# A change to a kernel

A Trainium2 kernel in raw Bass. Each change is traced through the code before it is run; then its result is given, and at the end why.

## The inputs

From the reference program:

~~~python
D_MODEL = 1024
BATCH = 1
SEQ = 1024
DEPTH = 1
DEC_BATCH = 8
DEC_SEQ = 1
PAST_LEN = 2048
PAGE_SIZE = 128
NSA_HEADS = 8
NSA_KV_HEADS = 2
NSA_HPG = NSA_HEADS // NSA_KV_HEADS
HEAD_DIM = 64
CMP_LEN = 32
CMP_STRIDE = 16
CMP_RATIO = CMP_LEN // CMP_STRIDE
CMP_HIDDEN = 256
SEL_BLOCK = 64
SEL_TOPK = 16
WINDOW = 512
Q_BLOCK = 128
SEL_BIG = 1e9
HG_HEADS = 4
HG_DK = 128
HG_DV = 128
HG_CHUNK = 64
REL_BUCKETS = 32
REL_MAX_DIST = 4096
D_FF = ((8 * D_MODEL // 3 + 127) // 128) * 128
CONV_W = 3
DN_ALPHA = (2.0 * DEPTH) ** 0.25
DN_BETA = (8.0 * DEPTH) ** -0.25
LN_EPS = 1e-5
NSA_QW = NSA_HEADS * HEAD_DIM
NSA_KVW = NSA_KV_HEADS * HEAD_DIM
HG_KW = HG_HEADS * HG_DK
HG_VW = HG_HEADS * HG_DV
IN_SIZES = (NSA_QW,) + (NSA_KVW,) * 6 + (3 * NSA_HEADS, HG_KW, HG_KW, HG_VW, HG_VW, 2 * D_MODEL)
D_IN = sum(IN_SIZES)
kernel_name = "nsa_hgrn2_parallel_deepnorm_adaln_step"
~~~

The reference program's inputs, by name, type and shape:

~~~text
x_prompt: float32 [1, 1024, 1024]
x_sample: float32 [8, 1, 1024]
cache_cmp_k: float32 [1, 160, 128, 2, 64]
cache_cmp_v: float32 [1, 160, 128, 2, 64]
cache_sel_k: float32 [1, 160, 128, 2, 64]
cache_sel_v: float32 [1, 160, 128, 2, 64]
cache_win_k: float32 [1, 8, 512, 2, 64]
cache_win_v: float32 [1, 8, 512, 2, 64]
state_hgrn: float32 [1, 8, 4, 128, 128]
state_ffn_conv: float32 [1, 8, 2, 2816]
page_table: int32 [8, 16]
c_prompt: float32 [1, 1024]
c_sample: float32 [8, 1024]
rel_table: float32 [32, 8]
hg_lower_bounds: float32 [2, 512]
w_ada: float32 [1, 1024, 6144]
b_ada: float32 [1, 6144]
w_in: float32 [1, 1024, 5400]
cmp_w1: float32 [1, 2, 2048, 256]
cmp_b1: float32 [1, 2, 256]
cmp_w2: float32 [1, 2, 256, 64]
cmp_b2: float32 [1, 2, 64]
cmp_pe: float32 [1, 2, 32, 64]
w_nsa_o: float32 [1, 512, 1024]
hg_norm_w: float32 [1, 128]
w_hg_o: float32 [1, 512, 1024]
w_out: float32 [1, 1024, 1024]
ln1_g: float32 [1, 1024]
ln1_b: float32 [1, 1024]
w_up: float32 [1, 1024, 2816]
w_gate: float32 [1, 1024, 2816]
conv_w: float32 [1, 3, 2816]
conv_b: float32 [1, 2816]
w_down: float32 [1, 2816, 1024]
ln2_g: float32 [1, 1024]
ln2_b: float32 [1, 1024]
~~~

## The kernel

This version passes the check below. Parts that the changes do not touch are left out, as marked.

~~~python
from contextlib import ExitStack
import math
import numpy as np
import concourse.bass as bass
from concourse import mybir
ALU = mybir.AluOpType
ACT = mybir.ActivationFunctionType
AX = mybir.AxisListType
F32 = mybir.dt.float32
F32R = mybir.dt.float32r
I32 = mybir.dt.int32
U32 = mybir.dt.uint32
P = 128
D = 1024
KD = D // P
L = 1024
NT = L // P
NB = 8
T = L + NB
# ... lines 20 to 22 left out
GD = KV * HD
STRIDE, CLEN = 16, 32
# ... lines 25 to 57 left out
def constants():
    c = {}
    c["c_ident"] = np.eye(P, dtype=np.float32)
    full = np.arange(R_TOEP) - (P - 1)
    win = np.arange(R_WTOEP) - (P - 1)
    c["c_oh_prompt"] = onehot(np.concatenate([buckets(full), np.where(win >= WIN, BUCKETS, buckets(win))]))
    tok = (np.arange(STRIDE)[:, None] + STRIDE * np.arange(CH)[None, :]).reshape(-1)
    wtok = (np.arange(4)[:, None] + 4 * np.arange(P)[None, :]).reshape(-1)
    dw = WIN - wtok
    ends = np.arange(NCD) * STRIDE + CLEN - 1
    c["c_oh_dec"] = onehot(np.concatenate([
        buckets(PAST - tok), np.where(dw >= WIN, BUCKETS, buckets(dw)), buckets(PAST - ends), buckets(np.zeros(1, int))]))
    bs, ss = np.arange(NCD) * STRIDE, np.arange(PAST // SELB) * SELB
    c["c_blkmap"] = ((bs[:, None] < ss[None, :] + SELB) & (bs[:, None] + CLEN > ss[None, :])).astype(np.float32)
    row = np.arange(NB * HEADS)
    c["c_samegroup"] = (row[:, None] // HPG == row[None, :] // HPG).astype(np.float32)
    c["c_seqof"] = (row[:, None] // HEADS == np.arange(NB)[None, :]).astype(np.float32)
    c["c_seqof_t"] = np.ascontiguousarray(c["c_seqof"].T)
    c["c_headof"] = (row[:, None] % HEADS == np.arange(HEADS)[None, :]).astype(np.float32)
    s, t = np.arange(P)[:, None], np.arange(P)[None, :]
    lev = [(s // (2 * h) == t // (2 * h)) & (s % (2 * h) < h) & (t % (2 * h) >= h) for h in (64, 32, 16, 8, 4, 2, 1)]
    lev = [lev[0] | lev[1] | lev[2]] + lev[3:] + [s == t]
    c["c_levels"] = np.stack(lev, 1).astype(np.int32)
    free = np.arange(PAST // SELB - 2)
    c["c_earlier"] = (free[None, :] < free[:, None]).astype(np.float32).reshape(1, -1)
    c["c_pagepart"] = np.stack([(np.arange(P) // 8 == j) for j in range(16)], 1).astype(np.float32).T.copy()
    c["c_chunkpart"] = (np.arange(P) % 8).astype(np.float32)[:, None]
    c["c_groupsum"] = (np.arange(P)[:, None] % 32 == np.arange(NB + 1)[None, :]).astype(np.float32)
    c["c_prompt_row"] = np.stack([(np.arange(NB + 1) == NB)] * P, 1).astype(np.float32)
    return c
def build(nc, a, o):
# ... lines 89 to 100 left out
    def sb(where, name, shape, dt=F32, side=None):
        return where.enter_context(nc.sbuf_tensor(name, shape, dt, side=side))
    with ExitStack() as ctx:
        PS = ctx.enter_context(nc.psum_tensor("PS", [P, 8, 512], F32))
# ... lines 105 to 113 left out
        m["x1"] = nc.dram_tensor("x1_rows", [T, D], F32)
# ... lines 115 to 179 left out
        def low(name, shape, offset, dt=F32):
            return nc.alloc_sbuf_tensor_at(name, shape, dt, offset=low0 + offset)
# ... lines 182 to 184 left out
        ff = {x: sem("fu_" + x) for x in ("mm_done", "hi_done", "lo_done")}
# ... lines 186 to 202 left out
def modulation_and_norm(nc, a, o, m, PS, sem):
    ident, adaT, hTh, hTl, epsc, cT, bT, gsum = (m[x] for x in ("ident", "adaT", "hTh", "hTl", "epsc", "cT", "bT", "gsum"))
    w_dram = a["w_ada"][0].rearrange("(k p) n -> p k n", p=P)
    consts_in, c_in, x_in = sem("m_consts_in"), sem("m_c_in"), [sem("m_x_in0"), sem("m_x_in1")]
# ... lines 207 to 213 left out
    with ExitStack() as st:
        def sb(name, shape, dt=F32):
            return st.enter_context(nc.sbuf_tensor(name, shape, dt))
# ... lines 217 to 229 left out
        def _(sp):
# ... lines 231 to 233 left out
            sp.dma_start(c[0:NB, :], a["c_sample"][:, :]).then_inc(c_in, 16)
            sp.dma_start(c[NB:NB + 1, :], a["c_prompt"][:, :]).then_inc(c_in, 16)
# ... lines 236 to 289 left out
        def _(act):
            act.wait_ge(c_in, 32)
# ... lines 292 to 302 left out
            for pair in range(2):
                row_copy(2 * pair)
                row_copy(2 * pair + 1)
                act.wait_ge(mods_ready, pair + 1)
# ... lines 307 to 312 left out
        def _(v):
# ... lines 314 to 339 left out
            def mods(pair):
                v.wait_ge(rowT_done, 2 * pair + 2)
# ... lines 342 to 347 left out
                v.wait_ge(mods_ready, pair + 1)
# ... lines 349 to 374 left out
class SplitWeights:
    def __init__(self, nc, st, sem, name, width, placed=None):
        if placed is None:
            self.raw = st.enter_context(nc.sbuf_tensor(name + "_raw", [P, 2, 4, width], F32))
# ... lines 379 to 388 left out
    def high(self, act, u, landed, free=None, cols=256):
        if free is not None:
            act.wait_ge(*free)
        for s in range(2):
            act.wait_ge(self.raw_in[s], landed)
            act.activation(r32(self.hi[:, u % 2, 4 * s:4 * s + 4, 0:cols]), self.raw[:, s, :, 0:cols], ACT.Copy).then_inc(self.hi_done, 1)
    def low(self, pool, u, landed, cols=256):
        for s in range(2):
            pool.wait_ge(self.hi_done, 2 * u + s + 1)
            pool.wait_ge(self.raw_in[s], landed)
            k = slice(4 * s, 4 * s + 4)
            pool.tensor_tensor(r32(self.lo[:, u % 2, k, 0:cols]), self.raw[:, s, :, 0:cols], self.hi[:, u % 2, k, 0:cols],
                               ALU.subtract).then_inc(self.lo_done, 1)
# ... lines 402 to 409 left out
def products(pe, PS, events, weights, mm_done, even_read, odd_read, h_in=()):
    unit = -1
    for e, (u, left, right, rows, cols) in enumerate(events):
# ... lines 413 to 419 left out
        product(pe, PS[0:rows, e % 8, 0:cols], left, right, KD).then_inc(mm_done, 1)
# ... lines 421 to 425 left out
def project_attention(nc, a, o, m, PS, sem):
    kv, qT, ksT, kwT, bg, ident = (m[x] for x in ("kv", "qT", "ksT", "kwT", "bg", "ident"))
    w_dram = a["w_in"][0].rearrange("(k p) n -> p k n", p=P)
    mm_done, spilled = sem("pa_mm_done"), sem("pa_spilled")
    even_read, odd_read, kT_done, kT_read, stored = (sem("pa_" + x) for x in ("even_read", "odd_read", "kT_done", "kT_read", "stored"))
    with ExitStack() as st:
# ... lines 432 to 449 left out
        def _(sp):
            for u, (z0, cols) in enumerate(units):
                for s in range(2):
# ... lines 453 to 459 left out
                    else:
                        sp.dma_start(weights.raw[:, s, :, 0:cols], w_dram[:, 4 * s:4 * s + 4, z0:z0 + cols]).then_inc(weights.raw_in[s], 16)
# ... lines 462 to 499 left out
        def read(eng, e, done):
            eng.wait_ge(mm_done, e + 1)
# ... lines 502 to 538 left out
def compress(nc, a, o, m, PS, sem):
# ... lines 540 to 553 left out
    RING = 4
# ... lines 555 to 561 left out
    with ExitStack() as st:
        def sb(name, shape, dt=F32):
            return st.enter_context(nc.sbuf_tensor(name, shape, dt))
        raw = sb("raw", [P, RING, STRIDE * GD])
# ... lines 566 to 625 left out
        def _(pool):
            pool.wait_ge(idx_ready, 2)
            def load(n):
                which, b = loads[n]
                if b is None:
                    src = o[("cmp_k_p", "cmp_v_p")[which]][0, 0].rearrange("(c s) g d -> c (s g d)", s=STRIDE)
                    pool.dma_start(raw[0:NCP + 1, n % RING, :], src).then_inc(raw_in[n % RING], 16)
# ... lines 633 to 661 left out
        def chunk_transposes(pe, n):
            pe.wait_ge(raw_in[n % RING], landed[n])
            c = NCP + 1 if loads[n][1] is None else CH
            for q in range(4):
                G = 4 * n + q
# ... lines 667 to 674 left out
        def _(pe):
# ... lines 676 to 695 left out
            def layer1(u):
                which, pr, mine = units[u]
# ... lines 698 to 701 left out
                pe.wait_ge(d1_done, mine[-1] + 1)
                pe.wait_ge(d2_done, mine[-1] + 1)
# ... lines 704 to 724 left out
            def layer2(u):
                which, pr, mine = units[u]
# ... lines 727 to 772 left out
        def read_chunks(eng, odd, done):
            for n in range(SEL0):
# ... lines 775 to 779 left out
                for half in range(2):
                    G = 4 * n + 2 * half + odd
# ... lines 782 to 829 left out
        def _(v):
# ... lines 831 to 881 left out
            def out(u):
                which, pr, mine = units[u]
# ... lines 884 to 922 left out
def decode_attention(nc, a, o, m, PS, sem):
# ... lines 924 to 926 left out
    NF = PAST // SELB - 2
# ... lines 928 to 941 left out
    with ExitStack() as st:
        def sb(name, shape, dt=F32):
            return st.enter_context(nc.sbuf_tensor(name, shape, dt))
# ... lines 945 to 958 left out
        earlier = sb("earlier", [R, NF * NF])
        S = sb("S_sel", [R, PAST + 1])
# ... lines 961 to 970 left out
        I = sb("imp_group", [R, PAST // SELB])
        G = sb("rank_gt", [R, NF, NF])
# ... lines 973 to 1121 left out
        def _(v):
# ... lines 1123 to 1158 left out
            mine = I[:, 1:NF + 1].unsqueeze(2).to_broadcast([R, NF, NF])
# ... lines 1160 to 1208 left out
def prompt_attention(nc, a, o, m, PS, sem):
# ... lines 1210 to 1220 left out
    for n, (j, i) in enumerate(steps):
        for g in range(KV):
            first.append(len(groups))
            mine = tiles(i)
# ... lines 1225 to 1233 left out
    w_in, w_high, w_low = (sem("pt_w_" + x) for x in ("in", "high", "low"))
    toep_in, h_in = [sem("pt_toep_in0"), sem("pt_toep_in1")], sem("pt_h_in")
    with ExitStack() as st:
        def sb(name, shape, dt=F32):
            return st.enter_context(nc.sbuf_tensor(name, shape, dt))
# ... lines 1239 to 1246 left out
        S = sb("scores", [P, 2, KV, SW])
# ... lines 1248 to 1269 left out
        def _(pool):
# ... lines 1271 to 1277 left out
            for n in range(NS):
# ... lines 1279 to 1285 left out
                if n == NT * (HPG - 1) + 3:
                    pool.wait_ge(w_high, 1)
                    pool.wait_ge(w_in, 16)
                    pool.tensor_tensor(r32(w_lo[:, :, :]), w_raw[:, :, :], w_hi[:, :, :], ALU.subtract).then_inc(w_low, 1)
# ... lines 1290 to 1292 left out
        def _(pe):
# ... lines 1294 to 1340 left out
            def values(n):
                i = steps[n][1]
                G = first[KV * (n + 1)]
# ... lines 1344 to 1347 left out
                mine = tiles(i)
# ... lines 1349 to 1369 left out
        def copy_groups(eng, n, g, odd, done):
            for G in range(first[KV * n + g], first[KV * n + g + 1]):
                if G % 2 != odd:
                    continue
                at, mine = groups[G]
# ... lines 1375 to 1386 left out
        def _(act):
# ... lines 1388 to 1403 left out
            for n in range(NS):
# ... lines 1405 to 1413 left out
                if n == NT * (HPG - 1) + 2:
                    act.wait_ge(w_in, 16)
                    act.activation(r32(w_hi[:, :, :]), w_raw[:, :, :], ACT.Copy).then_inc(w_high, 1)
        @block.vector
        def _(v):
# ... lines 1419 to 1454 left out
            def outputs(n):
                v.wait_ge(pv_done, n + 1)
                G = first[KV * (n + 1)]
# ... lines 1458 to 1480 left out
def project_hgrn(nc, a, o, m, PS, sem, at, keep):
# ... lines 1482 to 1484 left out
    mm_done, even_read, odd_read, lb_in, lb_mm, lb_ready, lb_exp, dve, sig_done, f_ready, ln_done = (sem("ph_" + x) for x in (
        "mm_done", "even_read", "odd_read", "lb_in", "lb_mm", "lb_ready", "lb_exp", "dve", "sig_done", "f_ready", "ln_done"))
    with ExitStack() as st:
# ... lines 1488 to 1512 left out
        def _(sp):
            sp.dma_start(lbR[:, :], a["hg_lower_bounds"].rearrange("l (h p) -> (l h) p", p=P)).then_inc(lb_in, 16)
            for u in range(1, len(units)):
                for s in range(2):
                    weights.room(sp, 2 * (u - 1) + s)
                    sp.dma_start(weights.raw[:, s, :, 0:width[u]], w_dram[:, 4 * s:4 * s + 4, units[u]:units[u] + width[u]])\
                        .then_inc(weights.raw_in[s], 16)
        @block.tensor
        def _(pe):
# ... lines 1522 to 1527 left out
            def low_pass(e):
# ... lines 1529 to 1531 left out
                last.then_inc(mm_done, 1)
# ... lines 1533 to 1548 left out
            for e in range(6, NEV):
# ... lines 1550 to 1555 left out
                product(pe, PS[0:rows, e % 8, 0:cols], left, right, KD).then_inc(mm_done, 1)
        @block.scalar
        def _(act):
# ... lines 1559 to 1562 left out
            for u in range(len(units)):
                for e in range(NEV):
                    if events[e][0] == u and e % 2 == 0:
                        act.wait_ge(mm_done, e + 1)
                        r, cols = events[e][3:]
                        act.activation(dst[e], PS[0:r, e % 8, 0:cols], ACT.Copy).then_inc(even_read, 1)
                if 1 <= u and u + 2 < len(units):
                    weights.high(act, u + 1, 16 * (u + 2), (mm_done, ends[u]))
# ... lines 1571 to 1580 left out
        def _(pool):
            for n in range(3):
                c = slice(W3 * n, W3 * n + W3)
# ... lines 1584 to 1589 left out
        def _(v):
# ... lines 1591 to 1604 left out
            for e in range(1, NEV, 2):
                v.wait_ge(mm_done, e + 1)
# ... lines 1607 to 1627 left out
def hgrn_and_merge(nc, a, o, m, PS, sem, at):
    ident, iv, ss, qh, kk, lf, fd, qd, kd, eend, S, epsc, ohT = (m[x] for x in (
        "ident", "iv", "ss", "qh", "kk", "lf", "fd", "qd", "kd", "eend", "state", "epsc", "ohT"))
    G, G1, oh, ol, branch = m["mix"], m["G1"], m["hTh"], m["h_low"], (m["oT"], m["ohT"])
# ... lines 1632 to 1642 left out
    h_rest, gate_done, gate_read = (sem("mg_" + x) for x in ("h_rest", "mm_done", "read"))
    o_hi, o_low, mm_done, first, second, mixed = (sem("mx_" + x) for x in ("o_hi", "o_low", "mm_done", "first", "second", "mixed"))
# ... lines 1645 to 1648 left out
    with ExitStack() as st:
# ... lines 1650 to 1666 left out
        RING = 6
# ... lines 1668 to 1689 left out
        def _(sp):
# ... lines 1691 to 1693 left out
            def gate_weights(u):
                for x in range(2):
                    weights.room(sp, 2 * u + x)
                    z = Z_MERGE + 256 * u
                    sp.dma_start(weights.raw[:, x], w_dram[:, 4 * x:4 * x + 4, z:z + 256]).then_inc(weights.raw_in[x], 16)
# ... lines 1699 to 1727 left out
            for u in range(NG, NU):
                c = slice(256 * (u - NG), 256 * (u - NG) + 256)
                weights.room(sp, 2 * u)
                for g in range(KV):
                    sp.dma_start(weights.raw[HD * g:HD * g + HD, 0], nsa[g][:, :, c]).then_inc(weights.raw_in[0], 16)
                weights.room(sp, 2 * u + 1)
                for x in range(2):
                    sp.dma_start(weights.raw[:, 1, 2 * x:2 * x + 2], hg[:, 2 * x:2 * x + 2, c]).then_inc(weights.raw_in[1], 16)
                if u == NG + 1:
                    sp.wait_ge(o_low, 6)
                    for i in range(4):
                        k = slice(2 * i, 2 * i + 2)
# ... lines 1740 to 1779 left out
        def _(pe):
            def chunk(h, c):
                vcols = slice(DV * h, DV * h + DV)
# ... lines 1783 to 1796 left out
            def gate(e, passes):
                u, j, n = gates[e]
                w, x = of_w(weights, u, P * j, P), of_h(m, W3 * n, W3)
                for p in passes:
# ... lines 1801 to 1805 left out
            for h in range(HH + 1):
                for w in range(9):
                    if h < HH:
# ... lines 1809 to 1819 left out
                        for c in range(NT):
                            cc = slice(P * c, P * c + P)
                            out = PS[:, 2 * (U % 2) + c // 4, P * (c % 4):P * (c % 4) + P]
                            if w < 3:
                                half = 64 >> w
                                for b in range(1 << w):
                                    r = slice(2 * half * b, 2 * half * b + half)
# ... lines 1827 to 1899 left out
            for e, (u, j, n, b) in enumerate(events):
# ... lines 1901 to 1911 left out
                c, w = slice(W3 * n, W3 * n + W3), of_w(weights, NG + u, P * j, P)
                product(pe, PS[:, e % 8, 0:W3], lambda k: w(4 * b + k), lambda k: (oh[:, 4 * b + k, c], ol[:, 4 * b + k, c]), 4)\
                    .then_inc(mm_done, 1)
        @block.scalar
        def _(act):
# ... lines 1917 to 1963 left out
            def split(n):
                c = slice(W3 * n, W3 * n + W3)
# ... lines 1966 to 1970 left out
            for e, (u, j, n) in enumerate(gates):
# ... lines 1972 to 2000 left out
            for u in range(NG, NU - 2):
                weights.high(act, u + 2, landed(u + 2), (mm_done, 12 * (u - NG + 1)))
# ... lines 2003 to 2007 left out
        def _(v):
# ... lines 2009 to 2117 left out
            for n in range(3):
                c = slice(W3 * n, W3 * n + W3)
# ... lines 2120 to 2124 left out
            for e, (u, j, n, b) in enumerate(events):
                d = (G1 if b else G)[:, 2 * u + j, W3 * n:W3 * n + W3]
                v.wait_ge(mm_done, e + 1)
# ... lines 2128 to 2131 left out
                    v.wait_ge(second, e // 2 + 1)
                    v.tensor_tensor(g, g, d, ALU.add).then_inc(mixed, 1)
def output_projection(nc, a, o, m, PS, sem, low):
    ident, adaT, mix, epsc, x1, h2h, h2l, w_high, w_low = (m[x] for x in ("ident", "adaT", "mix", "epsc", "x1", "h2h", "h2l", "w_high", "w_low"))
# ... lines 2136 to 2148 stand in the diff
    LO, HI = slice(0, 512), slice(512, D)
    with ExitStack() as st:
        y = low("x1_sb", [P, 3, D], 33024)
        z = low("x1_norm", [P, D], 45312)
        h2 = low("h2_tile", [P, 2, KD, P], 49408)
        gB = low("gate_all", [P, D], 57600)
        gr = low("gate_rows", [NB + 1, D], 61696)
# ... lines 2156 to 2158 left out
        one = low("prompt_row", [NB + 1, P], 140576)
        st6 = low("stats1", [P, 2, 2, 6], 141088)
        mv = low("mv1", [P, 2, 2], 141184)
        sd = low("sd1", [P, 2], 141216)
# ... lines 2163 to 2169 stand in the diff
            return slice(P * seq[s], P * seq[s] + rows[s])
        def pair(s):
            return 2 * ((s + 1) % 2)
        def modulated(s):
            return (h2[:, s % 2, :, 0:rows[s]], h2h[:, :, cols(s)], h2l[:, :, cols(s)])
        @block.sync
        def _(sp):
            def load(s):
                t = seq[s]
# ... lines 2179 to 2183 left out
            def store(s):
                t = seq[s]
                sp.wait_ge(scaled, s + 1)
                if s == LASTS:
                    sp.wait_ge(high_scaled, 2)
                sp.dma_start(x1[P * t:P * t + rows[s], :], y[0:rows[s], s % 3, :]).then_inc(x1_out[s % 3], 16)
            sp.dma_start(one[:, :], a["c_prompt_row"][:, :]).then_inc(one_in, 16)
            sp.dma_start(old[:, :], a["state_ffn_conv"][0].rearrange("b j f -> (b j) f")).then_inc(k_in, 16)
            sp.dma_start(cwR[0:3 * FT, :], a["conv_w"][0].rearrange("j (f p) -> (j f) p", p=P)).then_inc(k_in, 16)
            sp.dma_start(cwR[3 * FT:4 * FT, :], a["conv_b"][0].rearrange("(f p) -> f p", p=P)).then_inc(k_in, 16)
            for s in range(3):
# ... lines 2195 to 2202 stand in the diff
                store(s)
                if s + 3 < len(seq):
                    load(s + 3)
            for q in range(3):
                sp.wait_ge(x1_out[q], 16 * 3)
        @block.tensor
        def _(pe):
            for k in range(KD):
                last = pe.transpose(PS[0:NB + 1, 4 + k // 4, P * (k % 4):P * (k % 4) + P], adaT[:, 2 * KD + k, :], ident[:, :])
            last.then_inc(gr_mm, 1)
            def passes(s, k, c):
                (hi, lo), (wh, wl) = (x[:, k, cols(s)] for x in (h2h, h2l)), (x[k][:, c] for x in (w_high, w_low))
                return ((hi, wh), (hi, wl), (lo, wh))
            def quarter_rows(s, quarter):
# ... lines 2217 to 2223 stand in the diff
            def gate_row():
                pe.wait_ge(one_in, 16)
                pe.wait_ge(gr_read, 1)
                for half in range(2):
                    last = pe.matmul(PS[:, 6 + half, :], one[:, :], gr[:, 512 * half:512 * half + 512], start=True, stop=True)
                last.then_inc(gb_mm, 1)
            def constants(part):
                if part == 0:
                    pe.wait_ge(k_in, 16 * 3)
                    pe.transpose(PS[:, 4, 0:4 * FT], cwR[:, :], ident[0:4 * FT, 0:4 * FT])
                for f in range(FT // 2 * part, FT // 2 * part + FT // 2):
                    last = pe.transpose(PS[:, 5, 2 * NB * f:2 * NB * f + 2 * NB], old[:, P * f:P * f + P], ident[0:2 * NB, 0:2 * NB])
# ... lines 2236 to 2247 stand in the diff
                pe.wait_ge(norm2_done, s + 1)
                if s >= 2:
                    pe.wait_ge(h2_done, s - 1)
                    if s - 2 == LASTS:
                        pe.wait_ge(h2_half, 1)
                for k in range(KD):
                    out = PS[:, 4 + pair(s) + k // 4, P * (k % 4):P * (k % 4) + r] if s != DEC else PS[:, 4 + pair(s), NB * k:NB * k + NB]
                    last = pe.transpose(out, z[0:r, P * k:P * k + P], ident[0:r, 0:r])
                last.then_inc(tr_done, 1)
# ... lines 2257 to 2263 stand in the diff
                        last = pe.matmul(PS[:, 2 * n + kind, 0:T // 3], r32(wt[:, kind, k, :]), r32(ht[:, k, hc]), start=k + i == 0, stop=k == KD - 1 and i == 2)
                last.then_inc(ff["mm_done"], 1)
            for s in range(len(seq)):
                if s >= 2:
# ... lines 2268 to 2281 stand in the diff
                if s == 2:
                    pe.wait_ge(gb_read, 1)
                if s == 3:
                    pe.wait_ge(k_read, 2)
                if s >= 2:
                    transpose(s - 2)
                quarter_rows(s, 3).then_inc(mm_done, 1)
            pe.wait_ge(res_done, LASTS)
            first_feed(0, 0)
            transpose(LASTS - 1)
            pe.wait_ge(res_done, LASTS + 1)
            first_feed(1, 0)
            first_feed(0, 1)
            transpose(LASTS)
            first_feed(1, 1)
        @block.scalar
        def _(act):
            def split_high(s, k):
                act.activation(h2h[:, k, cols(s)].bitcast(F32R), mix[:, k, cols(s)], ACT.Copy).then_inc(mix_hi, 1)
            def deviation(s, sd_, mv_, stat, std):
                r, b = rows[s], s % 2
                act.wait_ge(stat, s + 1)
                act.activation(sd_[0:r, b:b + 1], mv_[0:r, b, 1:2], ACT.Sqrt, bias=epsc[0:r, :]).then_inc(std, 1)
            def modulate(s):
# ... lines 2306 to 2312 stand in the diff
            def high(s):
                act.wait_ge(h2_done, s + 1)
                if s == LASTS:
                    act.wait_ge(h2_half, 1)
                full, hi, lo = modulated(s)
                act.activation(hi.bitcast(F32R), full, ACT.Copy).then_inc(h2_hi, 1)
            def feed_high(kind):
                act.wait_ge(ff["raw_in"][kind], 16)
# ... lines 2321 to 2327 stand in the diff
                    deviation(s - 1, sdb, mvb, stat2_done, std2_done)
                    modulate(s - 2)
                    deviation(s, sd, mv, stat_done, std_done)
                    high(s - 2)
                    continue
                deviation(s, sd, mv, stat_done, std_done)
                if s >= 2 and s - 2 != DEC:
# ... lines 2335 to 2341 left out
            modulate(LASTS - 1)
            deviation(LASTS, sdb, mvb, stat2_done, std2_done)
            high(LASTS - 1)
            modulate(LASTS)
            high(LASTS)
        @block.gpsimd
        def _(pool):
            def lower(s):
                full, hi, lo = modulated(s)
                pool.wait_ge(h2_hi, s + 1)
                pool.tensor_tensor(lo.bitcast(F32R), full, hi, ALU.subtract).then_inc(h2_lo, 1)
            def feed_low(kind):
                pool.wait_ge(ff["hi_done"], kind + 1)
                pool.wait_ge(ff["raw_in"][kind], 16)
                pool.tensor_tensor(r32(wgl[:, kind, :, :]), raw[:, kind, :].rearrange("p (k n) -> p k n", k=KD), wgh[:, kind, :, :], ALU.subtract)\
                    .then_inc(ff["lo_done"], 1)
            pool.wait_ge(c_in, 32)
            for s in range(len(seq)):
                if s == LASTS:
                    lower(s - 2)
                r = rows[s]
                c = slice(0, D) if s < LASTS else LO
# ... lines 2364 to 2367 left out
                if s >= 2 and s < LASTS:
# ... lines 2369 to 2371 left out
            lower(LASTS - 1)
        @block.vector
        def _(v):
            own = Count(v, dve)
# ... lines 2376 to 2391 stand in the diff
            def statistics(src, s6, mv_, stat):
                for half in range(2):
                    own(v.bn_stats(s6[:, half, :], src[:, 512 * half:512 * half + 512]))
                own.wait()
                v.bn_aggr(mv_, s6).then_inc(stat, 1)
            def normalize(dst, src, mv_, sd_, std, n):
                v.wait_ge(std, n)
                own.then(v.reciprocal(sd_, sd_))
# ... lines 2400 to 2423 stand in the diff
                statistics(yt, st6[0:r, b], mv[0:r, b], stat_done)
                normalize(yt, yt, mv[0:r, b], sd[0:r, b:b + 1], std_done, s + 1).then_inc(norm_done, 1)
            def second_norm(s):
                r, b = rows[s], s % 2
                yt = y[0:r, s % 3, :]
                v.wait_ge(scaled, s + 1)
                statistics(yt, st6b[0:r, b], mvb[0:r, b], stat2_done)
                if s:
                    v.wait_ge(tr_done, s)
                else:
                    v.wait_ge(k_mm, 1)
                normalize(z[0:r, :], yt, mvb[0:r, b], sdb[0:r, b:b + 1], std2_done, s + 1).then_inc(norm2_done, 1)
            for s in range(LASTS):
                if s == DEC + 3:
                    modulate_decode()
                residual_norm(s)
                if s == 0:
                    v.wait_ge(k_mm, 1)
                    v.tensor_copy(cw[:, :], PS[:, 4, 0:4 * FT]).then_inc(k_read, 1)
                    v.tensor_copy(oldT[:, :, :, :].rearrange("p f b j -> p (f b j)"), PS[:, 5, 0:16 * FT]).then_inc(k_read, 1)
                if s:
                    second_norm(s - 1)
            second_norm(LASTS - 1)
            residual_norm(LASTS)
            yt = y[:, LASTS % 3, :]
            v.wait_ge(norm_done, LASTS + 1)
            v.tensor_tensor(yt[:, HI], yt[:, HI], g1[:, HI], ALU.mult).then_inc(high_scaled, 1)
            v.wait_ge(high_scaled, 1)
            v.tensor_tensor(yt[:, HI], yt[:, HI], b1[:, HI], ALU.add).then_inc(high_scaled, 1)
            v.wait_ge(high_scaled, 2)
            second_norm(LASTS)
# ... lines 2455 to 2461 stand in the diff
            full, hi, lo = modulated(s)
            v.wait_ge(h2_hi, s + 1)
            v.wait_ge(h2_half, 1)
            v.tensor_tensor(lo.bitcast(F32R), full, hi, ALU.subtract).then_inc(low_last, 1)
def ffn(nc, a, o, m, PS, sem, low):
    ident, adaT, epsc, x1, h2h, h2l = (m[x] for x in ("ident", "adaT", "epsc", "x1", "h2h", "h2l"))
    RAW, GRP, AR = 3, 3, 4
    raw_in, mm_done, hi_done, lo_done = (m["ff_sems"][x] for x in ("raw_in", "mm_done", "hi_done", "lo_done"))
# ... lines 2470 to 2473 left out
    LO, HI = slice(0, 512), slice(512, D)
    (c_in, c_mm, c_read, dve, up_read, conv_done, gelu_done, gate_read, act_hi, act_lo, new_read, new_stored,
     acc_read, g2_in, b2_in, stat_done, std_done, rec_done, norm_done, scaled, pool_own, last_read) = (
        sem("fu_" + x) for x in ("c_in", "c_mm", "c_read", "dve", "up_read", "conv_done", "gelu_done", "gate_read",
                                 "act_hi", "act_lo", "new_read", "stored", "acc_read", "g2_in", "b2_in",
                                 "stat_done", "std_done", "rec_done", "norm_done", "scaled", "pool_own", "last_read"))
    up_dram, gate_dram = (a[x][0].rearrange("(k p) n -> p k n", p=P) for x in ("w_up", "w_gate"))
# ... lines 2481 to 2483 left out
    rows = [slice(0, P)] * NT + [slice(64, 64 + NB)]
# ... lines 2485 to 2488 left out
    unit = {u: n for n, u in enumerate(units)}
# ... lines 2490 to 2492 left out
    group_of = {f: g for g, fs in enumerate(groups) for f in fs}
# ... lines 2494 to 2507 left out
    BANKS, DQ = 7, 256
    before = [("up", 0, 0), ("gate", 0, 0), ("up", 0, 1), ("gate", 0, 1)]
    outputs = before + [(kind, x, n) for kind, x in order for n in range(pieces[kind]) if (kind, x, n) not in before]
    at = {out: e for e, out in enumerate(outputs)}
    with ExitStack() as st:
        def sb(name, shape, dt=F32):
            return st.enter_context(nc.sbuf_tensor(name, shape, dt))
        raw, wgh, wgl, cw, oldT = (m[x] for x in ("ff_raw", "ff_wh", "ff_wl", "ff_cw", "ff_old"))
# ... lines 2516 to 2518 left out
        gB = low("gate_prompt_f", [P, D], 94464)
# ... lines 2520 to 2527 left out
        gr, newR = y[0:NB + 1, NT, :], y[32:32 + NB, NT, 0:4 * P]
        lastR = up[0:2 * FT, 0:P]
        one = low("prompt_row_f", [NB + 1, P], 77952 + 4 * T * (AR - 1))
        DR = slice(64, 64 + NB)
        drow, grow, ydec = cv[DR, 0:D], up[DR, 0:D], y[DR, NT, :]
        g2, b2 = raw[:, unit["gate", FT - 1] % RAW, :], raw[:, unit["down", FT - 2] % RAW, :]
# ... lines 2534 to 2546 left out
                eng.wait_ge(lo_done, n + 1)
        @block.sync
        def _(sp):
# ... lines 2550 to 2556 stand in the diff
                    sp.dma_start(ydec, x1[L:T, :]).then_inc(x_in, 16)
                if n >= RAW:
                    raw_free(sp, n - RAW)
                if kind == "down":
                    sp.dma_start(raw[:, n % RAW, :], down_dram[:, f, :]).then_inc(raw_in[n % RAW], 16)
                else:
                    src = (up_dram if kind == "up" else gate_dram)[:, :, P * f:P * f + P]
                    sp.dma_start(raw[:, n % RAW, :].rearrange("p (k n) -> p k n", k=KD), src).then_inc(raw_in[n % RAW], 16)
# ... lines 2565 to 2575 left out
            for n, t in enumerate(tiles):
# ... lines 2577 to 2587 left out
        def _(pe):
# ... lines 2589 to 2607 left out
            for kind, x in order:
                if kind in ("up", "gate"):
                    pe.wait_ge(lo_done, unit[kind, x] + 1)
                    s = int(kind == "gate")
                    for n, (t0, cols) in enumerate(TP):
# ... lines 2613 to 2616 left out
                        for k in range(KD):
                            for i, (wt, ht) in enumerate(((wgh, h2h), (wgh, h2l), (wgl, h2h))):
                                last = pe.matmul(PS[:, e % BANKS, 0:cols], r(wt[:, s, k, :]), r(ht[:, k, t0:t0 + cols]),
                                                 start=k + i == 0, stop=k == KD - 1 and i == 2)
                        last.then_inc(mm_done, 1)
                elif kind == "new":
# ... lines 2623 to 2627 left out
                    last.then_inc(mm_done, 1)
                elif kind == "last":
# ... lines 2630 to 2632 left out
                    pe.transpose(PS[0:2 * FT, e % BANKS, 0:P], upl[:, :, :].rearrange("p j f -> p (j f)"), ident[:, :]).then_inc(mm_done, 1)
                elif kind == "gates":
                    pe.wait_ge(c_in, 16)
                    pe.wait_ge(c_read, 3)
                    for half in range(2):
                        e = at[kind, x, half]
                        bank_free(e)
                        pe.matmul(PS[:, e % BANKS, :], one[:, :], gr[:, 512 * half:512 * half + 512], start=True, stop=True).then_inc(mm_done, 1)
                elif kind == "dec":
                    pe.wait_ge(actd_done, x + 1)
                    pe.wait_ge(raw_in[unit["down", x] % RAW], 16 * (unit["down", x] // RAW + 1))
                    for q in range(4):
                        last = pe.matmul(PS[32 * q:32 * q + NB, BANKS, 0:DQ], actd[:, x, :], raw[:, unit["down", x] % RAW, DQ * q:DQ * q + DQ],
                                         start=x == 0, stop=x == FT - 1)
                    last.then_inc(dec_done, 1)
                else:
                    fs = groups[x]
                    wide = 3 if x == NG - 1 else 0
                    def piece(n, some):
                        t, half = n // 2, n % 2
                        e = at[kind, x, n]
                        c = slice(512 * half, 512 * half + 512)
                        for f in some:
                            for i, (at_, wt) in enumerate(((acth, wdh), (acth, wdl), (actl, wdh))):
# ... lines 2657 to 2667 left out
                    for n in range(2 * NT):
                        if n < 2 * wide:
                            piece(n, fs[-1:]).then_inc(mm_done, 1)
                        else:
                            bank_free(at[kind, x, n])
                            piece(n, fs).then_inc(mm_done, 1)
        def down_done(eng, g):
            eng.wait_ge(mm_done, at["down", g, 2 * NT - 1] + 1)
        @block.scalar
        def _(act):
            def high(kind, f):
# ... lines 2679 to 2684 left out
                else:
                    act.wait_ge(raw_in[n % RAW], 16 * (n // RAW + 1))
                    if f:
                        act.wait_ge(mm_done, at[kind, f - 1, 2] + 1)
                    act.activation(r(wgh[:, int(kind == "gate"), :, :]), raw[:, n % RAW, :].rearrange("p (k n) -> p k n", k=KD),
                                   ACT.Copy).then_inc(hi_done, 1)
            for f in range(FT):
# ... lines 2692 to 2696 left out
                for n, (t0, cols) in enumerate(TP):
                    e = at["up", f, n]
                    act.wait_ge(mm_done, e + 1)
# ... lines 2700 to 2715 left out
            for n, t in enumerate(tiles):
                q, b = rows[t], n % 2
                act.wait_ge(stat_done, n + 1)
                act.activation(sd[q, b:b + 1], mv[q, b, 1:2], ACT.Sqrt, bias=epsc[q, :]).then_inc(std_done, 1)
# ... lines 2720 to 2722 left out
        def _(pool):
            def lower(kind, f):
# ... lines 2725 to 2729 left out
                pool.wait_ge(raw_in[n % RAW], 16 * (n // RAW + 1))
                h, l_ = (x[:, int(kind == "gate"), :, :] for x in (wgh, wgl))
                w = raw[:, n % RAW, :].rearrange("p (k n) -> p k n", k=KD)
                pool.tensor_tensor(r(l_), w, h, ALU.subtract).then_inc(lo_done, 1)
            def scale_down(f):
                n = unit["down", f]
                pool.wait_ge(raw_in[n % RAW], 16 * (n // RAW + 1))
                if f:
                    pool.wait_ge(lo_done, unit["down", f - 1] + 1)
                pool.tensor_tensor(wds[:, :], raw[:, n % RAW, :], gB[:, :], ALU.mult).then_inc(w_scaled, 1)
# ... lines 2740 to 2751 left out
            for n, t in enumerate(tiles):
# ... lines 2753 to 2767 left out
        def _(v):
# ... lines 2769 to 2771 left out
            for half in range(2):
                v.tensor_copy(gr[:, 512 * half:512 * half + 512], PS[0:NB + 1, 6 + half, :]).then_inc(c_read, 1)
# ... lines 2774 to 2790 left out
            def gate(f):
                v.wait_ge(gelu_done, f + 1)
                for n, (t0, cols) in enumerate(TP):
                    e = at["gate", f, n]
                    v.wait_ge(mm_done, e + 1)
                    v.tensor_tensor(cv[:, t0:t0 + cols], cv[:, t0:t0 + cols], PS[:, e % BANKS, 0:cols], ALU.mult).then_inc(gate_read, 1)
            def accumulate(g, t, half):
                e = at["down", g, 2 * t + half]
                d, s = y[:, t, 512 * half:512 * half + 512], PS[:, e % BANKS, :]
                v.wait_ge(mm_done, e + 1)
# ... lines 2801 to 2807 left out
            for kind, x in order[:-1]:
# ... lines 2809 to 2811 left out
                elif kind == "new":
                    e = at[kind, x, 0]
                    v.wait_ge(mm_done, e + 1)
# ... lines 2815 to 2819 left out
                elif kind == "last":
                    e = at[kind, x, 0]
                    v.wait_ge(mm_done, e + 1)
                    v.tensor_copy(lastR[:, :], PS[0:2 * FT, e % BANKS, 0:P]).then_inc(last_read, 1)
                elif kind == "gates":
                    for half in range(2):
                        e = at[kind, x, half]
                        v.wait_ge(mm_done, e + 1)
                        v.tensor_copy(gB[:, 512 * half:512 * half + 512], PS[:, e % BANKS, :]).then_inc(gate_in, 1)
# ... lines 2829 to 2838 left out
            def normalize(n, t):
# ... lines 2840 to 2844 left out
                v.bn_aggr(mv_, st6[q, b]).then_inc(stat_done, 1)
                if n:
                    scale_high(n - 1, tiles[n - 1])
                v.wait_ge(std_done, n + 1)
# ... lines 2849 to 2853 left out
            for q in range(4):
                v.tensor_copy(drow[:, DQ * q:DQ * q + DQ], PS[32 * q:32 * q + NB, BANKS, 0:DQ]).then_inc(dec_read, 1)
            own(v.tensor_copy(grow, gr[0:NB, :]))
# ... lines 2857 to 2864 left out
            for n, t in enumerate(tiles):
# ... lines 2866 to 2886 left out
def kernel(**inputs):
# ... lines 2888 to 2891 left out
    arrays.update(constants())
# ... lines 2893 to 2898 left out
~~~

## The check

Each version is built for the chip and then run in the instruction-level simulator with its race detector on. The run must end, and the outputs must be finite and agree with the reference within bounds. A version can fail by a data race, a semaphore race, a deadlock, NaN or inf, wrong values, a read of memory that it has not written, or a refusal by the build. The simulator fills memory that was never written with NaN and refuses most reads of bytes that still belong to an earlier tile. The race detector takes semaphore waits and drains, with what follows from them, as order. Queue order serves between TensorE's matmuls and transposes, except in the row-tile case below; on another engine it does not order a compute instruction's write after an earlier compute instruction's read, whatever the distance. It also counts as data races, when nothing orders them, two engines on one PSUM bank and 32-partition quadrant, reads included; two matmuls from different row tiles of one tiling mode into one bank and quadrant; and two Pool instructions in which different Q7 cores both read or both write the same 16 partitions, the cores being counted from each operand's start partition. A wait on an engine's compute instruction covers its earlier compute instructions. Most reads of SBUF or PSUM bytes last written under another tensor's name are refused, padding included.

## Change 1, to the kernel above

~~~diff
--- before.py
+++ after.py
@@ -2136,13 +2136,14 @@
     raw, wgh, wgl, cw, oldT = (m[x] for x in ("ff_raw", "ff_wh", "ff_wl", "ff_cw", "ff_old"))
     ff = m["ff_sems"]
     x_in, x1_out = ([sem(f"op_{x}{i}") for i in range(3)] for x in ("x_in", "x1_out"))
-    (one_in, c_in, k_in, gr_mm, gr_read, gb_mm, gb_read, k_mm, k_read, mix_hi, mix_lo, mm_done, dec_moved, gated, res_done, dve, stat_done, std_done,
+    (one_in, c_in, k_in, gr_mm, gr_read, gb_mm, gb_read, k_mm, k_read, mix_hi, mix_lo, mm_done, xd_ready, dec_moved, gated, res_done, dve, stat_done, std_done,
      norm_done, scaled, half_own, high_scaled, stat2_done, std2_done, norm2_done, tr_done, h2_done, h2_half, h2_hi, h2_lo, low_last, pool_own) = (
         sem("op_" + x) for x in (
-            "one_in", "c_in", "k_in", "gr_mm", "gr_read", "gb_mm", "gb_read", "k_mm", "k_read", "mix_hi", "mix_lo", "mm_done", "dec_moved", "gated",
+            "one_in", "c_in", "k_in", "gr_mm", "gr_read", "gb_mm", "gb_read", "k_mm", "k_read", "mix_hi", "mix_lo", "mm_done", "xd_ready", "dec_moved", "gated",
             "res_done", "dve", "stat_done", "std_done", "norm_done", "scaled", "half_own", "high_scaled", "stat2_done", "std2_done", "norm2_done",
             "tr_done", "h2_done", "h2_half", "h2_hi", "h2_lo", "low_last", "pool_own"))
-    seq = [0, 1, 2, 3, NT, 4, 5, 6, 7]
+    seq = [0, NT, 1, 2, 3, 4, 5, 6, 7]
+    mine = KD // 2
     DEC, LASTS = seq.index(NT), len(seq) - 1
     rows = [P if t < NT else NB for t in seq]
     DQ = D // 4
@@ -2163,7 +2164,7 @@
         st6b = low("stats2", [P, 2, 2, 6], 141248)
         mvb = low("mv2", [P, 2, 2], 141344)
         sdb = low("sd2", [P, 2], 141376)
-        tmp = raw[:, 2, :]
+        xd = low("mix_decode", [P, KD, NB], 141920)
         old, cwR = low("conv_state_rows", [2 * NB, FF], 45312), low("conv_rows", [4 * FT, P], 141408)
         block = st.enter_context(nc.Block())
         def cols(s):
@@ -2195,8 +2196,9 @@
                 load(s)
             sp.dma_start(g1[:, :], a["ln1_g"].to_broadcast([P, D])).then_inc(c_in, 16)
             sp.dma_start(b1[:, :], a["ln1_b"].to_broadcast([P, D])).then_inc(c_in, 16)
-            sp.wait_ge(mix_lo, len(seq) + 1)
-            for n, (name, f) in enumerate((("w_up", 0), ("w_gate", 0))):
+            sp.wait_ge(xd_ready, 1)
+            sp.wait_ge(mix_lo, len(seq))
+            for n, (name, f) in enumerate((("w_up", 0), ("w_gate", 0), ("w_up", 1))):
                 src = a[name][0].rearrange("(k p) n -> p k n", p=P)[:, :, P * f:P * f + P]
                 sp.dma_start(raw[:, n, :].rearrange("p (k n) -> p k n", k=KD), src).then_inc(ff["raw_in"][n], 16)
             for s in range(len(seq)):
@@ -2217,7 +2219,7 @@
                 half = quarter // 2
                 for k in range(4 * (quarter % 2), 4 * (quarter % 2) + 4):
                     if half == 0 and k % 4 == 0:
-                        pe.wait_ge(mix_lo, s + 2 if s else k // 4 + 1)
+                        pe.wait_ge(mix_lo, s + 1 if s else k // 4 + 1)
                     for i, (x_, w_) in enumerate(passes(s, k, slice(512 * half, 512 * half + 512))):
                         last = pe.matmul(PS[:, pair(s) + half, :], r32(x_), r32(w_), start=k + i == 0, stop=k == KD - 1 and i == 2)
                 return last
@@ -2236,12 +2238,12 @@
                 if part:
                     last.then_inc(k_mm, 1)
             def decode_rows(s):
-                pe.wait_ge(mix_lo, s + 2)
+                pe.wait_ge(xd_ready, 1)
                 for k in range(KD):
-                    for i in range(3):
+                    for i, w_ in enumerate((w_high, w_low)):
                         for q in range(4):
-                            x_, w_ = passes(s, k, slice(DQ * q, DQ * q + DQ))[i]
-                            last = pe.matmul(PS[32 * q:32 * q + NB, pair(s), 0:DQ], x_, w_, start=k + i == 0, stop=k == KD - 1 and i == 2)
+                            last = pe.matmul(PS[32 * q:32 * q + NB, pair(s), 0:DQ], xd[:, k, :], w_[k][:, DQ * q:DQ * q + DQ],
+                                             start=k + i == 0, stop=k == KD - 1 and i == 1)
                 return last
             def transpose(s):
                 r = rows[s]
@@ -2257,7 +2259,7 @@
             def first_feed(kind, n):
                 if n == 0:
                     pe.wait_ge(ff["lo_done"], kind + 1)
-                pe.wait_ge(h2_lo, (3, 7)[n])
+                pe.wait_ge(h2_lo, (4, 7)[n])
                 for k in range(KD):
                     hc = slice(T // 3 * n, T // 3 * n + T // 3)
                     for i, (wt, ht) in enumerate(((wgh, h2h), (wgh, h2l), (wgl, h2h))):
@@ -2268,14 +2270,12 @@
                     pe.wait_ge(res_done, s - 1)
                 if s == DEC:
                     decode_rows(s).then_inc(mm_done, 1)
-                    transpose(s - 2)
+                    constants(1)
                     continue
                 quarter_rows(s, 0)
                 quarter_rows(s, 1)
                 if s == 0:
                     gate_row()
-                if s == 1:
-                    constants(1)
                 quarter_rows(s, 2)
                 if s == 0:
                     constants(0)
@@ -2306,7 +2306,7 @@
                 act.wait_ge(tr_done, s + 1)
                 if s >= 2:
                     act.wait_ge(h2_lo, s - 1)
-                for k in range(KD if s < LASTS else KD // 2):
+                for k in range(KD if s < LASTS else mine):
                     ins = act.activation(h2[:, s % 2, k, :], PS[:, 4 + pair(s) + k // 4, P * (k % 4):P * (k % 4) + P], ACT.Identity,
                                          bias=adaT[:, 3 * KD + k, NB:NB + 1], scale=scf[:, k, NB:NB + 1])
                 ins.then_inc(h2_done, 1)
@@ -2321,7 +2321,7 @@
                 act.activation(r32(wgh[:, kind, :, :]), raw[:, kind, :].rearrange("p (k n) -> p k n", k=KD), ACT.Copy).then_inc(ff["hi_done"], 1)
             split_high(0, slice(0, 4))
             split_high(0, slice(4, 8))
-            for s in range(1, len(seq)):
+            for s in range(2, len(seq)):
                 split_high(s, slice(0, KD))
             for s in range(len(seq)):
                 if s == LASTS:
@@ -2376,16 +2376,17 @@
             def split_low(n, s, k):
                 v.wait_ge(mix_hi, n + 1)
                 v.tensor_tensor(h2l[:, k, cols(s)].bitcast(F32R), mix[:, k, cols(s)], h2h[:, k, cols(s)], ALU.subtract).then_inc(mix_lo, 1)
+            v.tensor_copy(xd[:, :, :], mix[:, :, L:T]).then_inc(xd_ready, 1)
             split_low(0, 0, slice(0, 4))
             split_low(1, 0, slice(4, 8))
             v.wait_ge(gr_mm, 1)
             v.tensor_copy(gr[:, :], PS[0:NB + 1, 4:6, :].rearrange("p a n -> p (a n)")).then_inc(gr_read, 1)
             own(v.tensor_scalar(scf[:, :, :], adaT[:, 4 * KD:5 * KD, :], 1.0, None, ALU.add))
-            for s in range(1, len(seq)):
-                split_low(s + 1, s, slice(0, KD))
+            for s in range(2, len(seq)):
+                split_low(s, s, slice(0, KD))
             v.wait_ge(gb_mm, 1)
             v.tensor_copy(gB[:, :], PS[:, 6:8, :].rearrange("p a n -> p (a n)")).then_inc(gb_read, 1)
-            v.wait_ge(mix_lo, len(seq) + 1)
+            v.wait_ge(mix_lo, len(seq))
             v.wait_ge(gb_read, 1)
             v.wait_ge(gr_read, 1)
             own.wait()
@@ -2400,24 +2401,21 @@
                 return v.tensor_scalar(dst, src, mv_[:, 0:1], sd_, ALU.subtract, ALU.mult)
             def modulate_decode():
                 v.wait_ge(tr_done, DEC + 1)
-                v.wait_ge(h2_lo, DEC - 1)
+                v.wait_ge(h2_done, DEC)
                 d = h2[:, DEC % 2, :, 0:NB]
                 own.then(v.tensor_tensor(d, PS[:, 4 + pair(DEC), 0:NB * KD].rearrange("p (k n) -> p k n", n=NB), scf[:, :, 0:NB], ALU.mult))
                 v.tensor_tensor(d, d, adaT[:, 3 * KD:4 * KD, 0:NB], ALU.add).then_inc(h2_done, 1)
             def residual_norm(s):
                 r, b = rows[s], s % 2
-                yt, tm = y[0:r, s % 3, :], tmp[0:r, :]
+                yt = y[0:r, s % 3, :]
+                tm = PS[0:r, pair(s):pair(s) + 2, :].rearrange("p a n -> p (a n)")
                 v.wait_ge(mm_done, s + 1)
                 v.wait_ge(x_in[s % 3], 16 * (s // 3 + 1))
-                if s:
-                    v.wait_ge(res_done, s)
                 if s == DEC:
-                    for q in range(4):
+                    for q in range(1, 4):
                         v.tensor_copy(tm[:, DQ * q:DQ * q + DQ], PS[32 * q:32 * q + NB, pair(s), 0:DQ]).then_inc(dec_moved, 1)
-                    v.wait_ge(dec_moved, 4)
-                    v.tensor_tensor(tm, tm, gr[0:NB, :], ALU.mult).then_inc(gated, 1)
-                else:
-                    v.tensor_tensor(tm, PS[:, pair(s):pair(s) + 2, :].rearrange("p a n -> p (a n)"), gB[:, :], ALU.mult).then_inc(gated, 1)
+                    v.wait_ge(dec_moved, 3)
+                v.tensor_tensor(tm, tm, gr[0:NB, :] if s == DEC else gB[:, :], ALU.mult).then_inc(gated, 1)
                 v.wait_ge(gated, s + 1)
                 v.scalar_tensor_tensor(yt, yt, ALPHA, tm, ALU.mult, ALU.add).then_inc(res_done, 1)
                 v.wait_ge(res_done, s + 1)
@@ -2455,7 +2453,7 @@
             s = LASTS
             v.wait_ge(tr_done, s + 1)
             v.wait_ge(h2_lo, s - 1)
-            for k in range(KD // 2, KD):
+            for k in range(mine, KD):
                 ins = v.tensor_scalar(h2[:, s % 2, k, :], PS[:, 4 + pair(s) + k // 4, P * (k % 4):P * (k % 4) + P], scf[:, k, NB:NB + 1],
                                       adaT[:, 3 * KD + k, NB:NB + 1], ALU.mult, ALU.add)
             ins.then_inc(h2_half, 1)
@@ -2550,7 +2548,7 @@
             sp.dma_start(one[:, :], a["c_prompt_row"][:, :]).then_inc(c_in, 16)
             stores = 0
             for n, (kind, f) in enumerate(units):
-                if n < 2:
+                if n < RAW:
                     continue
                 if n == RAW:
                     sp.dma_start(y[:, 0:NT, :], x1[0:L, :].rearrange("(t p) n -> p t n", p=P)).then_inc(x_in, 16)
~~~

### Trace

1. Hunks in order.
 - Semaphore list: `xd_ready` is added; `seq` becomes `[0, NT, 1, ..., 7]`, so DEC goes from 4 to 1, LASTS stays 8; `mine = KD // 2 = 4`.
 - `tmp = raw[:, 2, :]` goes; `xd` [P, 8, 8] F32 is placed at low offset 141920.
 - Sync: waits `xd_ready` 1 and `mix_lo` 9 instead of 10, and feeds three raw slots, `("w_up", 1)` into slot 2.
 - `quarter_rows`: `mix_lo` wait s+2 becomes s+1.
 - `decode_rows`: plain `xd` times `w_high`, `w_low`; 2 passes, not 3.
 - `first_feed`: `h2_lo` 3 becomes 4 for n = 0.
 - PE loop: `constants(1)` moves into the DEC trip, replacing `transpose(s - 2)`.
 - Scalar: split loop from 2; `mine` in modulate.
 - Vector: `xd` copy, split indices, `modulate_decode` wait, `residual_norm` in PSUM, `mine`.
 - ffn sync: skips n < RAW = 3 instead of n < 2.

2. Space of `xd`: `cwR` is at 141408 with P·4 = 512 bytes per partition, ending at 141920. `xd` takes 8·8·4 = 256 bytes, to 142176. It starts exactly where `cwR` ends. The end of the low area is left out; growth is 256 bytes, so no sum is formed.

3. `mix_lo` counts. Vector: `split_low(0,...)`, `split_low(1,...)` give 2; s = 2..8 give 7 more, total 9 = len(seq). Sync waits 9. Tile s >= 2 is done at count s+1: s = 2 gives 3, s = 8 gives 9. `quarter_rows(s)` waits s+1, matching. `split_low(s, s, ...)` waits `mix_hi` s+1: scalar gives 2 for tile 0, then s = 2 gives 3. Matches. s = 1 is DEC and never enters `quarter_rows`.

4. h2h, h2l columns of the decode token in the mix split: earlier they held mix split; now `cols(1)` of h2h is first written by `high(1)`, after `h2_done` 2. `cols(s)` uses `seq[s]`; for NT this is slice(1024, 1032). Those bytes belong to m["hTh"]-like storage and are written before they are read by `lower(1)`. Nothing reads them in the matmuls with `w_high` and `w_low`, as `passes` is called only from `quarter_rows`.

5. `decode_rows` operands: `xd[:, k, :]` F32 stationary, 8 columns; `w_[k][:, DQ*q:...]`, F32 moving 256. Before, `x_`, `w_` were also used without r32, so F32 in both. Are `w_high` and `w_low` typed F32? The use `r32(w_)` elsewhere implies a base F32 view, and the old code passed `w_` unwrapped. `xd` full precision times (high + low) equals the product. Start flag at k = 0, i = 0 for each q; stop at k = 7, i = 1. The outputs are four 32-row quadrants of one bank, pair(1) = 2·((2)%2) = 0, bank 0. Different column tiles, same row tile; each quadrant is its own zero region. Readiness of `w_high`, `w_low` at s = 1: `quarter_rows(0)` already reads all k and both halves before it.

6. PSUM pair mapping: pair(0) = 2, pair(1) = 0, pair(2) = 2. `decode_rows(1)` writes bank 0; s = 0 wrote banks 2, 3. No earlier phase check changed: in the old code s = 1 used banks 0, 1 too. At s >= 2, the PE waits `res_done` s-1; `quarter_rows(2)` writes banks 2, 3 after `res_done` 1, which is residual 0.

7. `residual_norm` now computes `tm` in PSUM. `tm = PS[0:r, pair:pair+2]`, 1024 columns. For a prompt tile: `tensor_tensor(tm, tm, gB)` has one PSUM input, in place, F32. Then `scalar_tensor_tensor(yt, yt, ALPHA, tm)` has one PSUM input. `gated` s+1 orders it. `res_done` then releases the bank to the PE. The removed `v.wait_ge(res_done, s)` guarded reuse of `tmp`. With alternating bank pairs, the next write is to banks that the PE rewrote after `res_done`, and the wait after, `v.wait_ge(res_done, s + 1)`, is inside every trip anyway.

8. The decode case, s = 1, r = 8. `tm` = PS[0:8, 0:2, :]. Rearranged columns 0..255 lie in bank 0, partitions 0..7: exactly where q = 0 sits. So q from 1 to 3 is copied: q = 1 to columns 256..511 of bank 0, q = 2, 3 to columns 512..1023, bank 1. Source partitions 32q..32q+7. Does q = 1 destination overlap another source? Sources are in partitions 32+; destinations in 0..7. No. Three increments, wait 3. Input quadrant differs from output quadrant; this is one tensor input, not an is_A case. `gr[0:NB, :]` starts at partition 0 in SBUF and `tm` at PSUM partition 0. Legal.

9. Bank 1 at the decode trip: did an earlier accessor exist? The PE never writes bank 1 in partitions 0..7 at s = 1. Prior phase's users of bank 1 precede the block. PE's next use of bank 1 is `quarter_rows(3)`, behind `res_done` 2. Vector writes complete before `res_done` 2. Does the PE at s = 2 touch banks 0, 1? pair(2) = 2; transpose uses 4 + pair. No.

10. `transpose` banks. `transpose(s)` writes 4 + pair(s). In loop: s = 2 calls transpose(0) → banks 6, 7; s = 3 calls transpose(1) → bank 4; s = 8 calls transpose(6); afterwards 7, 8. DEC trip used to do transpose(2); now trips 2..8 cover 0..6, tail covers 7, 8. All nine. Before s = 2, `gb_read` 1 is waited (banks 6, 7 held gate row); before s = 3, `k_read` 2 (banks 4, 5 constants). Old lines were the same and order survives.

11. `constants(0)` in s = 0, `constants(1)` in the DEC trip s = 1, as before by trip number. Bank 4, 5: `gr` was read from banks 4, 5; constants(0) runs after `gate_row`, which waits `gr_read`. Vector `k_mm` 1 is waited at s = 0 in Vector after `residual_norm(0)`, which needs of the PE `mm_done` 1 only. `constants(1)` follows `decode_rows` needing `xd_ready`, the first Vector instruction. No cycle: PE at s = 1 waits nothing from later Vector work. `old` sits at 45312, the place of `z`; `second_norm(0)` waits `k_mm` 1 before writing `z`. Held.

12. Vector loop order: `if s == DEC + 3: modulate_decode()`, so at s = 4 before `residual_norm(4)`. It waits `tr_done` 2, given by transpose(1) in PE trip 3. That needs `norm2_done` 2, from `second_norm(1)`, Vector trip s = 2. PE trip 3 waits `res_done` 2. Vector at trip 3: `residual_norm(3)` needs `mm_done` 4, issued at the end of PE trip 3, after transpose(1). Fine. `norm2_done` 2 happens in trip 2. Good.

13. `modulate_decode` waits `h2_done` DEC = 1 in place of `h2_lo` DEC-1 = 0. Purpose: `h2_done` must count in order: modulate(0) is the scalar's increment 1, the decode's is 2, modulate(2) is 3. `modulate(0)`: `tr_done` 1, by PE trip 2. The scalar calls modulate(s-2) at trip s unless s-2 == DEC: trip 2 does modulate(0). In trip 2 the scalar first does `deviation(2)`, needing `stat_done` 3, from `residual_norm(2)` in Vector trip 2. Vector reaches `modulate_decode` in trip 4, so the modulate(0) can complete. Where `deviation(s-1, sdb...)` sits is left out, but needs `stat2_done` from Vector trips no later than s.

14. Can modulate(2) increment `h2_done` before the decode's? modulate(2), scalar trip 4, waits `tr_done` 3 and `h2_lo` 1. transpose(2) is in PE trip 4. And before it in scalar trip 4, `deviation(4, ...)` waits `stat_done` 5, from `residual_norm(4)`, after `modulate_decode` on Vector's queue. bn_aggr's increment covers earlier Vector instructions, so the decode increment comes first. transpose(2) also waits `h2_done` s-1 = 1: slot 0 of PSUM, banks 6, 7, read by modulate(0). transpose(3) waits 2, the decode read of bank 4. Closed by in-order counts.

15. `high(1)`, scalar trip 3 or later: the trip for it waits `h2_done` 2. If in scalar trip 3 high(1) came before something Vector needs to reach trip 4, a deadlock would occur. Old code: DEC = 4, modulate_decode at Vector trip 7, after trip 6; high(4) would have come in scalar trip 6 by an "s-2" schedule, the same relative offset. Vector trip 3's needs from scalar are `std_done` 4 and `std2_done` 3; in scalar trip 3 `deviation(3)` leads. Whether `high(1)` follows `deviation(2, sdb, ...)` in trip 3 stands in left-out lines 2335 to 2341; the offset DEC+2 against DEC+3 is unchanged by the diff, so the printed lines show no new cycle.

16. Slot 1 of `h2` for decode: DEC % 2 = 1, the first use of that slot, so the dropped `h2_lo` wait has no earlier reader to protect. But `old` at 45312 spans 2816·4 = 11264 bytes to 56576, across slot 1 (53504 to 57600). The PE reads `old` in `constants(1)`. Vector waited `k_mm` 1 in trip 0, before trip 4. `high(1)` and `lower(1)` read only columns 0:8, which `modulate_decode` wrote under the name `h2`. modulate(3) waits `h2_lo` 2, the decode's lower.

17. `first_feed(kind, 0)` reads columns 0..343 of h2h and h2l: tiles 0, 1, 2 at s = 0, 2, 3. `lower(3)` is the fourth increment: 4 is right. n = 1 reads columns 344..687: tiles 2..5 at s = 3..6, count 7. Banks: `first_feed(0,0)` writes bank 0 after `res_done` 8, when residual 7 (banks 0, 1) has finished with `tm`; banks 2 and 3 wait for `res_done` 9.

18. Raw slot 2: the DMA could hit bytes under `mix` if raw is overlaid there. `mix_lo` 9 implies `mix_hi` 9, so both splits have read; `xd_ready` covers the copy of columns L:T. `tmp` no longer uses the slot, under any printed line. So who else reads `raw[:, 2]` before ffn? `feed_high` and `feed_low` use kinds 0 and 1 only.

19. ffn: n < 3 is skipped; n == RAW = 3 still triggers the `y` load. Slot 2's semaphore gets 16 once from output_projection; ffn waits 16·(2//3 + 1) = 16. The weight must be units[2]; `units` is built in left-out lines, so ("up", 1) there cannot be confirmed. `raw_free(sp, 0)` at n = 3 is untouched.

20. Decode rows in the rings: `load` and `store` take `rows[s]` and `seq[s]`, the Pool scale `rows[s]`; y slot 1 holds 8 rows at s = 1, then 128 at s = 4. Each slot stores three times (0,3,6; 1,4,7; 2,5,8), so 16·3 holds. Left-out Pool lines cannot be read for DEC.

21. Weighing. No fault is found in printed lines. The riskiest new access is the in-place `tm` in PSUM, with the decode gather into banks 0 and 1; it is closed by `pe.wait_ge(res_done, s - 1)` and `v.wait_ge(dec_moved, 3)`. What remains open is the identity of units[2] and the bytes above 141920. The forecast is that the version will pass; should it not, wrong values or a foreign-bytes read come next.

Verdict before the run: it passes the check (chance of passing: 82 in 100).

### Result

The version passed the check.

## Why change 1 passed

A near version failed with a data race:

~~~text
PsumBankConflict: PSUM bank conflict (core 0): DVE READ(PS) and the earlier Activation READ(PS) both use PSUM bank 6, partitions 0-31, and nothing orders them: the earlier instruction is Activation instruction #902 and engine DVE is only synchronized with Activation instructions through #900.
Prior Instruction I-15457 : ACT Activation wait:S[op_h2_lo]>=7 out=[dt.float32@h2_tile_14542_set:[[2048, 128], [1, 128]]] in=[dt.float32@PS_set+3072:[[4096, 128], [1, 128]], dt.float32@adaT_set+224:[[432, 128], [1, 1]], dt.float32@scale_f1_14547_set+8:[[72, 128], [1, 1]], 0] func=ActivationFunctionType.Identity 
[cut]
~~~

From that version to this one:

~~~diff
--- before.py
+++ after.py
@@ -2144,5 +2144,5 @@
             "tr_done", "h2_done", "h2_half", "h2_hi", "h2_lo", "low_last", "pool_own"))
     seq = [0, NT, 1, 2, 3, 4, 5, 6, 7]
-    mine = KD // 2 - 1
+    mine = KD // 2
     DEC, LASTS = seq.index(NT), len(seq) - 1
     rows = [P if t < NT else NB for t in seq]
~~~

The easiest place to break is the last tile, which two engines modulate together. `pair(s)` at s = 8 gives 2, so the source `PS[:, 4 + pair(s) + k // 4, ...]` is bank 6 for k = 0 to 3 and bank 7 for k = 4 to 7. Scalar runs `range(KD if s < LASTS else mine)` and Vector `range(mine, KD)`. Both wait for `tr_done` and `h2_lo`, and neither waits for the other. `mine = KD // 2` is 4, so Scalar reads only bank 6 and Vector only bank 7.

The near version has `mine = KD // 2 - 1`, which is 3. Vector then also takes k = 3, in bank 6. The message's Activation read I-15457 fits Scalar's k = 0: `PS_set+3072` is 6·512, `adaT_set+224` is 24·9 + 8, and `op_h2_lo` >= 7 is s - 1. The cut message does not print the DVE instruction; likely it is the k = 3 `tensor_scalar`.

The deciding rule is the message's: two reads in one bank and quadrant with nothing ordering them. The Trainium skill's PSUM page agrees: a ScalarE read with a VectorE read of one bank and quadrant raises `PSUM_COLLISION` on trn2, even at disjoint columns. The named near version on a chip: not run.

The trace in hindsight. The forecast was right. The deciding point got no step: step 1 lists `mine` as 4 in both loops, but the trace never asks which banks Scalar and Vector read at LASTS. Step 21 names the in-place `tm` as riskiest instead. Steps 7, 8 and 14 do close the real risks of `tm` and of the `h2_done` count from printed lines. Steps 15, 19 and 20 rest in part on left-out lines, and step 2 forms no total. The pass settles their doubts for the simulator: no deadlock around `high(1)`, the right weight in the third raw slot, and no refused read above 141920.

To carry over. When two engines split one tile's PSUM reads by an index, in the same 32-partition quadrants, and nothing orders the reads of one after those of the other, compute the bank of each index on both sides; the split must fall on a bank boundary, even for reads of disjoint columns.
